# A change to a kernel

A Trainium2 kernel in Tile. Each change is traced through the code before it is run; then its result is given, and at the end why.

## The inputs

From the reference program:

~~~python
D_MODEL = 2048
BATCH = 1
SEQ = 256
DEPTH = 2
CHUNK = 64
Q_BLOCK = 128
N_MIXERS = 2
CONV_WIDTH = 31
N_HEADS = 16
QK_NOPE_DIM = 128
QK_ROPE_DIM = 64
V_HEAD_DIM = 128
Q_LORA_RANK = 512
KV_LORA_RANK = 512
D_FF = 4 * D_MODEL
ROPE_THETA = 10000.0
NORM_EPS = 1e-6
LN_EPS = 1e-5
N_CONV_LAYERS = (DEPTH + 1) // 2
N_MLA_LAYERS = DEPTH // 2
kernel_name = "hybrid_conformer_conv_mla_sqrelu_trunk"
_drawn_inputs = setup_inputs
def setup_inputs(seed: int = 0) -> dict:
    key = jax.random.key(seed)
    ks = iter(jax.random.split(key, 32))
    f32 = jnp.float32
    def dense(shape, fan_in):
        return jax.random.normal(next(ks), shape, f32) * (fan_in ** -0.5)
    def gain(shape):
        return 1.0 + 0.02 * jax.random.normal(next(ks), shape, f32)
    def bias(shape):
        return 0.02 * jax.random.normal(next(ks), shape, f32)
    Nc, Nm, D = N_CONV_LAYERS, N_MLA_LAYERS, D_MODEL
    x = jax.random.normal(next(ks), (BATCH, SEQ, D), f32)
    positions = jnp.broadcast_to(jnp.arange(SEQ, dtype=jnp.int32)[None, :], (BATCH, SEQ))
    return {
        "x": x,
        "positions": positions,
        "norm_mixer_g": gain((DEPTH, D)),
        "norm_mlp_g": gain((DEPTH, D)),
        "conv_w_pw1": dense((Nc, D, 2 * D), D),
        "conv_b_pw1": bias((Nc, 2 * D)),
        "conv_w_dw": dense((Nc, CONV_WIDTH, D), CONV_WIDTH),
        "conv_b_dw": bias((Nc, D)),
        "conv_ln_g": gain((Nc, D)),
        "conv_ln_b": bias((Nc, D)),
        "conv_w_pw2": dense((Nc, D, D), D),
        "conv_b_pw2": bias((Nc, D)),
        "mla_w_in": dense((Nm, D, Q_LORA_RANK + KV_LORA_RANK + QK_ROPE_DIM), D),
        "mla_q_norm_g": gain((Nm, Q_LORA_RANK)),
        "mla_kv_norm_g": gain((Nm, KV_LORA_RANK)),
        "mla_w_q_up": dense((Nm, Q_LORA_RANK, N_HEADS * (QK_NOPE_DIM + QK_ROPE_DIM)), Q_LORA_RANK),
        "mla_w_kv_up": dense((Nm, KV_LORA_RANK, N_HEADS * (QK_NOPE_DIM + V_HEAD_DIM)), KV_LORA_RANK),
        "mla_w_o": dense((Nm, N_HEADS * V_HEAD_DIM, D), N_HEADS * V_HEAD_DIM),
        "mlp_w1": dense((DEPTH, D, D_FF), D),
        "mlp_w2": dense((DEPTH, D_FF, D), D_FF),
        "final_norm_g": gain((D,)),
    }
def setup_inputs(seed=0):
    import zlib
    import numpy as np
    out = dict(_drawn_inputs(seed))
    spreads = {}
    factors = {'norm_mixer_g': 4.019,
     'conv_b_pw1': 4.105,
     'conv_ln_g': 3.94,
     'conv_ln_b': 4.626,
     'conv_b_pw2': 2.671,
     'mla_q_norm_g': 8.0,
     'mla_kv_norm_g': 8.0,
     'final_norm_g': 2.905}
    for name, (base, spread) in spreads.items():
        noise = np.random.default_rng([zlib.crc32(name.encode()), seed]).standard_normal(out[name].shape)
        drawn = base * np.exp(spread * noise) if base else spread * noise
        out[name] = __import__('jax').numpy.asarray(drawn.astype(out[name].dtype))
    for name, factor in factors.items():
        out[name] = (out[name] * factor).astype(out[name].dtype)
    return out
~~~

## The kernel

This version passes the check below. Parts that the changes do not touch are left out, as marked.

~~~python
import math
from contextlib import ExitStack
from fractions import Fraction
import concourse.bass as bass
import concourse.tile as tile
from concourse import mybir
from concourse._compat import with_exitstack
from concourse.masks import make_identity
F32 = mybir.dt.float32
F32R = mybir.dt.float32r
BF16 = mybir.dt.bfloat16
I32 = mybir.dt.int32
AF = mybir.ActivationFunctionType
ALU = mybir.AluOpType
AX = mybir.AxisListType
P = 128
D = 2048
KC = D // P
T = 2
S = T * P
FF = 4 * D
NB = 512
NNB = D // NB
W = 31
PAD = W - 1
H = 16
DN = 128
DR = 64
DV = 128
QR = 512
KR = 512
CHUNK = 64
HALVES = 2
PAD_CONST = 24
PAD_SMALL = 32
PAD_RIGHT = 48
PAD_KV = 8
PAD_O = 56
WB = 6
LOOK = WB // 2 - 1
LAST_PE = 22
SIDE = 2
LAST_SIDE = (3, 6, 4)
JOIN = 14
LEAD = 7
# ... lines 46 to 52 stand in the diff
LN_EPS = 1e-5
SCALE = (DN + DR) ** -0.5
NEG = -1.0e30
TWO_PI = 2.0 * math.pi
def two_pi_parts(n, bits=6):
    rest = Fraction("6.283185307179586476925286766559005768394338798750")
    parts, lsb = [], Fraction(1, 8)
    for _ in range(n):
        q = (rest // lsb) * lsb
        parts.append(float(q))
        rest -= q
        lsb /= 1 << bits
    return parts
PI_PARTS = two_pi_parts(9)
@with_exitstack
def trunk_kernel(
    ctx: ExitStack,
    tc: tile.TileContext,
    x: bass.AP,
    positions: bass.AP,
    norm_mixer_g: bass.AP,
    norm_mlp_g: bass.AP,
    conv_w_pw1: bass.AP,
    conv_b_pw1: bass.AP,
    conv_w_dw: bass.AP,
    conv_b_dw: bass.AP,
    conv_ln_g: bass.AP,
    conv_ln_b: bass.AP,
    conv_w_pw2: bass.AP,
    conv_b_pw2: bass.AP,
    mla_w_in: bass.AP,
    mla_q_norm_g: bass.AP,
    mla_kv_norm_g: bass.AP,
    mla_w_q_up: bass.AP,
    mla_w_kv_up: bass.AP,
    mla_w_o: bass.AP,
    mlp_w1: bass.AP,
    mlp_w2: bass.AP,
    final_norm_g: bass.AP,
    inv_freq: bass.AP,
    out: bass.AP,
):
    nc = tc.nc
    PSUM = bass.MemoryType.PSUM
    const = ctx.enter_context(tc.tile_pool(name="const", bufs=1))
    main = ctx.enter_context(tc.tile_pool(name="main", bufs=1))
    wpool = ctx.enter_context(tc.tile_pool(name="wpool", bufs=2))
    small = ctx.enter_context(tc.tile_pool(name="small", bufs=2))
    psum, psum_cx = {}, [ExitStack()]
    def repool(name, **banks):
        psum_cx[0].close()
        psum_cx[0] = ExitStack()
        psum.clear()
        for kind, n in banks.items():
            psum[kind] = psum_cx[0].enter_context(tc.tile_pool(name=kind + name, bufs=n, space=PSUM, reuse_waits="tile"))
    ctx.callback(lambda: psum_cx[0].close())
    const.tile([P, PAD_CONST], F32, name="pad_const")
    small.tile([P, PAD_SMALL], F32, tag="pad_small", name="pad_small", bufs=1)
    edge = ctx.enter_context(tc.tile_pool(name="edge", bufs=1, side="right"))
# ... lines 112 to 114 left out
    def nm(s):
        uid[0] += 1
        return f"{s}_{uid[0]}"
    def acc_tile():
        return psum["acc"].tile([P, NB], F32, tag="acc", name=nm("acc"))
    def tr_tile():
        return psum["tr"].tile([P, NB], F32, tag="tr", name=nm("tr")) if "tr" in psum else acc_tile()
    def load(srcs, nj):
        raw = wpool.tile([P, nj, sum(src.shape[-1] for src in srcs)], F32, tag="raw", name=nm("raw"), bufs=3)
        at = 0
        for src in srcs:
            nc.sync.dma_start(raw[:, :, at : at + src.shape[-1]], src)
            at += src.shape[-1]
        return raw
    def split_half(raw, h, eng):
        _, nj, cols = raw.shape
        js = slice(h * nj // 2, (h + 1) * nj // 2)
        hi = wpool.tile([P, nj // 2, cols], F32R, tag="hi", name=nm("hi"), bufs=WB)
        lo = wpool.tile([P, nj // 2, cols], F32R, tag="lo", name=nm("lo"), bufs=WB)
        nc.scalar.activation(hi, raw[:, js, :], AF.Copy)
        eng.tensor_tensor(lo, raw[:, js, :], hi.bitcast(F32), op=ALU.subtract)
        return hi, lo
    def split(raw, eng):
        half = raw.shape[1] // 2
        parts = [split_half(raw, h, eng) for h in range(2)]
        def at_j(j):
            hi, lo = parts[j // half]
            return hi[:, j % half, :], lo[:, j % half, :]
        return at_j
    def load_split(srcs, nj):
        return split(load(srcs, nj), nc.vector)
    def rows(w, k0, nk, c0, n):
        return w[k0 * P : (k0 + nk) * P, c0 : c0 + n].rearrange(
            "(j p) n -> p j n", p=P
        )
    def mm3(ps, sh, sl, mh, ml, start, stop):
        nc.tensor.matmul(ps, sh, mh, start=start, stop=False)
        nc.tensor.matmul(ps, sl, mh, start=False, stop=False)
        nc.tensor.matmul(ps, sh, ml, start=False, stop=stop)
    def hi_part(ps, hi, scale=1.0):
        nc.scalar.activation(hi, ps, AF.Copy, scale=scale)
    def lo_part(ps, hi, lo, scale=None):
        if scale is None:
            nc.vector.tensor_tensor(lo, ps, hi.bitcast(F32), op=ALU.subtract)
        else:
            nc.vector.scalar_tensor_tensor(
                out=lo, in0=ps, scalar=scale, in1=hi.bitcast(F32), op0=ALU.mult, op1=ALU.subtract
            )
    def rsqrt(ms, n, eps, name):
        v = small.tile([P, n], F32, tag=f"v{name}", name=nm("v"))
        y = small.tile([P, n], F32, tag=f"y{name}", name=nm("y"))
        t = small.tile([P, n], F32, tag=f"t{name}", name=nm("t"))
        nc.vector.tensor_scalar(v, ms, scalar1=eps, scalar2=None, op0=ALU.add)
        nc.scalar.activation(t, v, AF.Sqrt)
        nc.vector.reciprocal(y, t)
        nc.vector.scalar_tensor_tensor(out=t, in0=y, scalar=-0.5, in1=y, op0=ALU.mult, op1=ALU.mult)
        nc.vector.tensor_tensor(t, t, v, op=ALU.mult)
        nc.vector.scalar_tensor_tensor(out=y, in0=t, scalar=1.5, in1=y, op0=ALU.add, op1=ALU.mult)
        return y
    def warm(fn):
        w = small.tile([P, 1], F32, tag="warm", name=nm("warm"))
        nc.scalar.activation(w, ident[:, 0:1], fn)
    def keep_warm(src, n):
        pt = acc_tile()
        for i in range(n):
            nc.tensor.transpose(pt[:, i % 4 * P : (i % 4 + 1) * P], src, ident)
    def rms_rstd(ssq, n_parts, dim, name):
        ms = small.tile([P, T], F32, tag=f"ms{name}", name=nm("ms"))
        if n_parts > 1:
            nc.vector.tensor_reduce(ms, ssq, axis=AX.X, op=ALU.add)
            nc.vector.tensor_scalar(ms, ms, scalar1=1.0 / dim, scalar2=None, op0=ALU.mult)
        else:
            nc.vector.tensor_scalar(ms, ssq[:, :, 0], scalar1=1.0 / dim, scalar2=None, op0=ALU.mult)
        return rsqrt(ms, T, EPS, name)
    def to_T(src, k0, hi, lo, gain, pt=None):
        pt = pt if pt is not None else tr_tile()
        for j in range(2):
            for t in range(T):
                nc.tensor.transpose(
                    pt[:, j * S + t * P : j * S + (t + 1) * P],
                    src[:, t, (k0 + j) * P : (k0 + j + 1) * P],
                    ident,
                )
        ps = [pt[:, j * S : (j + 1) * S] for j in range(2)]
        for j in range(2):
            hi_part(ps[j], hi(k0 + j), gain[:, k0 + j : k0 + j + 1])
        for j in range(2):
            lo_part(ps[j], hi(k0 + j), lo(k0 + j), gain[:, k0 + j : k0 + j + 1])
    repool("c", acc=4, tr=1, sum=3)
    xs = main.tile([P, T, D], F32, name="xs")
    for h in range(2):
        for t in range(T):
            (nc.sync, nc.scalar)[t].dma_start(
                xs[:, t, h * (D // 2) : (h + 1) * (D // 2)],
                x[0, t * P : (t + 1) * P, h * (D // 2) : (h + 1) * (D // 2)],
# ... lines 210 to 214 left out
    def stage_rows(pool, srcs, queue):
        stage = pool.tile([P, P], F32, tag="stage", name=nm("stage"), bufs=6)
# ... lines 217 to 221 left out
    def turn(dst, stage):
        n = dst.shape[-1]
# ... lines 224 to 226 left out
    n_vecs, n_vecs2 = (sum(r for _, r in v) for v in (vec_rows, vec_rows2))
# ... lines 228 to 234 left out
    def right_pool(name, bufs):
        xt_cx[0].close()
        xt_cx[0] = ExitStack()
        return xt_cx[0].enter_context(tc.tile_pool(name=name, bufs=bufs, side="right", reuse_waits="tile"))
    ctx.callback(lambda: xt_cx[0].close())
    def open_xt(name):
        pool = right_pool(name, 1)
        xt[:] = [
            pool.tile([P, KC // NNB, 2 * S], F32R, name=nm("xt")) for _ in range(NNB)
        ]
    xhl = lambda k: xt[k // 4][:, k % 4, :]
    xh = lambda k: xhl(k)[:, :S]
    xl = lambda k: xhl(k)[:, S:]
    open_xt("xt0")
    scratch = main.tile([P, NB], F32, name="scratch")
    xh_kt = lambda k, t: xh(k)[:, t * P : (t + 1) * P]
    xl_kt = lambda k, t: xl(k)[:, t * P : (t + 1) * P]
    def residual_stage(last, gain, r_scale=None):
        ssq = small.tile([P, T, NNB], F32, tag="ssq", name=nm("ssq")) if last else None
        def add(n, ps, t):
            sl = slice(n * NB, (n + 1) * NB)
            if r_scale is None:
                nc.vector.tensor_tensor(xs[:, t, sl], ps[t], xs[:, t, sl], op=ALU.add)
            else:
                nc.vector.scalar_tensor_tensor(
                    out=xs[:, t, sl], in0=ps[t], scalar=r_scale[:, t : t + 1], in1=xs[:, t, sl],
                    op0=ALU.mult, op1=ALU.add,
                )
        def prepare(n, only=None):
            sl = slice(n * NB, (n + 1) * NB)
            if last:
                if gain is not None:
                    for j in range(2):
                        to_T(xs, 4 * n + 2 * j, xh, xl, gain)
                for t in range(T) if only is None else [only]:
                    nc.scalar.activation(scratch, xs[:, t, sl], AF.Square, accum_out=ssq[:, t, n : n + 1])
        return ssq, add, prepare
    def product_A(w, k_lo, nk, hi, lo, add, prepare, blocks=range(NNB), due=(), finish=None, before=None):
        due = list(due)
        for n in blocks:
            ps = [acc_tile() for _ in range(T)]
            n_end = 3 if finish is not None and n == blocks[-1] else 0
            wjs = []
            def products(u, t):
                for j in range(4):
                    k = 4 * u + j
                    mm3(ps[t], hi(k, t), lo(k, t), *wjs[u](j), k == 0, k == nk - 1)
            for u in range(nk // 4):
                wjs.append(load_split([rows(w, k_lo + 4 * u, 4, n * NB, NB)], 4))
                if u < nk // 4 - n_end:
                    for j in range(4):
                        k = 4 * u + j
                        for t in range(T):
                            mm3(ps[t], hi(k, t), lo(k, t), *wjs[u](j), k == 0, k == nk - 1)
                while due:
                    prepare(due.pop(0))
                if u == 0 and n_end:
                    before()
            if n_end:
                for t in range(T):
                    for u in range(nk // 4 - n_end, nk // 4):
                        products(u, t)
                    add(n, ps, t)
                    prepare(n, t)
                    finish(t)
            else:
                for t in range(T):
                    add(n, ps, t)
# ... lines 303 to 465 stand in the diff
        ln_g = vecs2[:, 0:KC]
        ln_b = vecs2[:, KC : 2 * KC]
        g_q = vecs2[:, 2 * KC : 2 * KC + QR // P]
        g_kv = vecs2[:, 2 * KC + QR // P :]
        NW = W * KC // 4
        w_dw = cv.tile([P, W * KC], F32, name="w_dw")
        vecs_rows = stage_rows(cv, vec_rows, nc.scalar)
        xn = cv.tile([P, T, D], F32, tag="tok", name="xn")
        b2 = cv.tile([P, D], F32, name="b2")
        cn = cv.tile([P, T, D], F32, tag="tok", name="cn")
        sh = cv.tile([P, KC, S], F32R, name="sh")
        sl_ = cv.tile([P, KC, S], F32R, name="sl_")
        stats = cv.tile([P, T, KC // 2, 6], F32, name="stats")
        UC = 2
        NU = UC * KC
        raws, wjs = {}, {}
        def conv_load(n):
            if n < NU:
                c, k = n // UC, n % UC * 8
                raws[n] = load(
                    [rows(conv_w_pw1[0], k, 8, c * P, P), rows(conv_w_pw1[0], k, 8, D + c * P, P)], 8
                )
            elif n < NU + KC // 2:
                raws[n] = load([rows(conv_w_pw2[0], 2 * (n - NU), 2, 0, 2 * NB)], 2)
        def conv_half(n, h):
            if n < NU + KC // 2:
                wjs[n, h] = split_half(raws[n], h, nc.gpsimd if 0 < n + h and (n, h) < (NU + 1, 1) else nc.vector)
        def conv_split(n):
            conv_half(n, 0)
            conv_half(n, 1)
        def conv_w(n, j):
            half = raws[n].shape[1] // 2
            hi, lo = wjs[n, j // half]
            return hi[:, j % half, :], lo[:, j % half, :]
        def conv_mm(c, k0, nk=4):
            for k in range(k0, k0 + nk):
                wh, wl = conv_w(UC * c + k // 8, k % 8)
                for b in range(2):
                    bs = slice(b * P, (b + 1) * P)
                    o = pss[c][b][:, :S]
                    nc.tensor.matmul(o, wh[:, bs], xh(k), start=k == 0, stop=False)
                    nc.tensor.matmul(o, wh[:, bs], xl(k), start=False, stop=False)
                    nc.tensor.matmul(o, wl[:, bs], xh(k), start=False, stop=k == KC - 1)
# ... lines 509 to 512 left out
        def sum_tile():
            return psum["sum"].tile([P, NB], F32, tag="sum", name=nm("sum"))
# ... lines 515 to 518 left out
        def glu(c):
            ub = ubs[c] = cv2.tile([P, PAD + S], F32, tag="ub", name=nm("ub"), bufs=3)
            (nc.vector if c == KC - 1 else nc.gpsimd).memset(ub[:, 0:PAD], 0.0)
            sg = cv2.tile([P, S], F32, tag="sg", name=nm("sg"), bufs=1)
            va, ga = pss.pop(c)
            nc.scalar.activation(sg, ga[:, :S], AF.Sigmoid, bias=b_pw1[:, KC + c : KC + c + 1])
            if c == KC - 1:
                nc.vector.scalar_tensor_tensor(
                    out=ub[:, PAD:], in0=va[:, :S], scalar=b_pw1[:, c : c + 1], in1=sg, op0=ALU.add, op1=ALU.mult
                )
            else:
                vb = cv2.tile([P, S], F32, tag="vb", name=nm("vb"), bufs=1)
                nc.scalar.activation(vb, va[:, :S], AF.Identity, bias=b_pw1[:, c : c + 1])
                nc.gpsimd.tensor_tensor(ub[:, PAD:], vb, sg, op=ALU.mult)
        def product(c, w):
            pr = cv2.tile([P, S], F32, tag="tp", name=nm("tp"), bufs=sum(LAST_SIDE))
            nc.scalar.activation(pr, ubs[c][:, w : w + S], AF.Copy, scale=tap(c, w))
            return pr
        def diag(c, w):
            dg = cv2.tile([P, P], F32, tag="dg", name=nm("dg"), bufs=LAST_PE)
            nc.scalar.activation(dg, ident, AF.Copy, scale=tap(c, w))
            return dg
        dgs, last_sum, turns = [], [], {}
        def last_products(w0, w1):
            for w in range(w0, w1):
# ... lines 544 to 546 left out
        def start_sum(c):
# ... lines 548 to 554 left out
            else:
                pcs[c] = acc_tile()[:, :S]
                o = sum_tile()[:, :S]
                last_sum.append(o)
# ... lines 559 to 562 left out
            left[c] = list(range(w + n, W))
            left[c].insert(min(JOIN, len(left[c]) - 1), None)
        def side_sum(c):
            ps = sides[c]
            step = 1
            while step < len(ps):
                for i in range(0, len(ps) - step, 2 * step):
                    nc.gpsimd.tensor_tensor(ps[i], ps[i], ps[i + step], op=ALU.add)
                step *= 2
        def dve_tap(c):
            w = left[c].pop(0)
            out = pcs[c]
            if w is None:
                nc.vector.tensor_tensor(out, out, sides[c][0], op=ALU.add)
                return
            if c == KC - 1 and w == LAST_PE + n_side(c):
                nc.vector.tensor_scalar(
                    out, ubs[c][:, w : w + S], scalar1=tap(c, w), scalar2=b_dw[:, c : c + 1],
                    op0=ALU.mult, op1=ALU.add,
                )
                return
            if not left[c]:
                if c == KC - 1:
                    half = cv2.tile([P, S], F32, tag="half", name=nm("half"), bufs=1)
                    nc.vector.scalar_tensor_tensor(
                        out=half, in0=ubs[c][:, w : w + S], scalar=tap(c, w), in1=out, op0=ALU.mult, op1=ALU.add
                    )
                    nc.vector.tensor_tensor(ca_part(c), last_sum[0], half, op=ALU.add)
                    return
                out = ca_part(c)
            nc.vector.scalar_tensor_tensor(
                out=out, in0=ubs[c][:, w : w + S], scalar=tap(c, w), in1=pcs[c], op0=ALU.mult, op1=ALU.add
            )
        def dve_taps(c, fill):
            n, last = 0, turns.get("last")
            lead = 0 if c in (0, KC - 1) else LEAD
            while sum(len(v) for v in left.values()) > rest(c):
# ... lines 600 to 613 left out
                last = turns["last"] = k
# ... lines 615 to 641 left out
        for i in range(4):
            w_rows.append(cv.tile([P, P], F32, tag="stage", name=nm("stage"), bufs=6))
# ... lines 644 to 648 left out
        with tc.manual_schedule():
# ... lines 650 to 654 left out
            for h in range(2):
                hs = slice(h * D // 2, (h + 1) * D // 2)
# ... lines 657 to 782 left out
            for m in range(NP):
# ... lines 784 to 787 left out
                for j in range(2):
                    k = 2 * m + j
                    wh, wl = conv_w(NU + m, j)
                    for b in range(2):
                        bs = slice(b * NB, (b + 1) * NB)
# ... lines 793 to 799 left out
                sl = slice(i * NB, (i + 1) * NB)
                nc.vector.tensor_tensor(xs[:, t, sl], xs[:, t, sl], b2[:, sl], op=ALU.add)
        ssq, add, prepare = residual_stage(True, g_mlp[0])
# ... lines 803 to 806 left out
    HR = DR // 2
    with tc.tile_pool(name="rt", bufs=1, reuse_waits="tile") as rt:
# ... lines 809 to 817 left out
        MAGIC = 1.5 * 2.0**23
# ... lines 819 to 822 left out
        def turns(dst, src, unit):
            nc.vector.tensor_scalar(
                dst, src, scalar1=1.0 / (TWO_PI * unit), scalar2=MAGIC, op0=ALU.mult, op1=ALU.add
# ... lines 826 to 857 left out
    ssq = mlp(0, ssq, g_mix[1])
    with ExitStack() as cx:
        at = cx.enter_context(tc.tile_pool(name="at", bufs=1, reuse_waits="tile"))
        at2 = cx.enter_context(tc.tile_pool(name="at2", bufs=2, reuse_waits="tile"))
        def rope(dst, src, t, nh, eng):
            a, b = src[:, :, 0:HR], src[:, :, HR:DR]
            cb = cos[:, t : t + 1, :].broadcast_to([P, nh, HR])
            sb = sin[:, t : t + 1, :].broadcast_to([P, nh, HR])
# ... lines 866 to 872 left out
        HG = 4
# ... lines 874 to 878 left out
        units, pieces = [], {}
        def unit(key, srcs, shape):
# ... lines 881 to 889 left out
        def q_units(g):
            hs = slice(g * HG, (g + 1) * HG)
# ... lines 892 to 906 left out
        raws, parts = {}, {}
        def u_load(n):
            if n < len(units):
                srcs, shape = units[n]
                raw = raws[n] = wpool.tile(shape, F32, tag="raw", name=nm("raw"), bufs=3)
# ... lines 912 to 919 left out
        def w_at(key, j):
            n = pieces[key]
            half = units[n][1][1] // 2
            hi, lo = parts[n, j // half]
# ... lines 924 to 974 left out
            return [gp[0].tile([P, HG, S], F32R, tag=tag + c, name=nm(tag + c)) for c in "hl"]
# ... lines 976 to 978 left out
        def kv_piece(g, i, c):
            key = ("kvu", g, i)
# ... lines 981 to 986 left out
            if c < 2:
                o = po[:, :S]
                ns = slice(c * (DN + DV), c * (DN + DV) + DN)
                for j in range(NJ):
                    wh, wl = w_at(key, j)
# ... lines 992 to 995 left out
            else:
# ... lines 997 to 999 left out
                for j in range(NJ):
                    wh, wl = (a.rearrange("p (h n) -> p h n", h=2)[:, :, DN:] for a in w_at(key, j))
                    mm3(o, kvh[:, j, ts], kvl[:, j, ts], wh, wl, j == 0, j == NJ - 1)
                nc.vector.tensor_copy(vvs[g][:, t, 2 * i * DV : 2 * (i + 1) * DV], po[:, : 2 * DV])
        def qn_piece(g, i):
            key = ("qn", g)
# ... lines 1006 to 1011 left out
            for j in range(NJ):
                wh, wl = w_at(key, j)
# ... lines 1014 to 1017 left out
        def qp_piece(g, t):
            key = ("qp", g)
# ... lines 1020 to 1022 left out
            for j in range(NJ):
                wh, wl = w_at(key, j)
# ... lines 1025 to 1029 left out
            hl = qps[g, t] = at2.tile([P, HG, 2, DR], F32R, tag="qhl", name=nm("qhl"))
# ... lines 1031 to 1043 left out
        def qp_turn(g, m):
# ... lines 1045 to 1054 left out
            hs = slice(2 * m, 2 * m + 2)
# ... lines 1056 to 1115 left out
        def o_piece(k):
# ... lines 1117 to 1120 left out
            wh, wl = w_at(("o", m), j)
            for b in range(2):
                bs = slice(b * NB, (b + 1) * NB)
                for t in range(T):
                    mm3(ps_o[b][t], oh_kt(k, t), ol_kt(k, t), wh[:, bs], wl[:, bs], k == 0, k == H - 1)
        with tc.manual_schedule():
# ... lines 1127 to 1133 left out
            ps = [[acc_tile() for _ in range(2)] for _ in range(T)]
            for k in range(KC):
# ... lines 1136 to 1140 left out
                wh, wl = w_at(("kv", u), j)
# ... lines 1142 to 1150 left out
            ps = [acc_tile() for _ in range(T)]
            for k in range(KC):
# ... lines 1153 to 1156 left out
                wh, wl = w_at(("q", u), j)
# ... lines 1158 to 1212 left out
            for g in range(NG):
                for i in range(HG):
                    h = g * HG + i
                    n = -(-len(work) // (HG - i))
                    todo, work = work[:n], work[n:]
# ... lines 1218 to 1245 left out
        ssq, add, prepare = residual_stage(True, g_mlp[1])
# ... lines 1247 to 1255 left out
    def gained(t, n):
        sl = slice(n * NB, (n + 1) * NB)
        nc.vector.tensor_tensor(xs[:, t, sl], xs[:, t, sl], fin["g"][:, sl], op=ALU.mult)
    def finish(ssq, t):
        v = small.tile([P, 1], F32, tag="msf", name=nm("ms"))
        w = small.tile([P, 1], F32, tag="wsf", name=nm("ws"))
        y = small.tile([P, 1], F32, tag="ysf", name=nm("ys"))
        q = small.tile([P, 1], F32, tag="qsf", name=nm("qs"))
        n = NNB - 1
        nc.vector.scalar_tensor_tensor(
            out=part[t], in0=ssq[:, t, n : n + 1], scalar=1.0 / D, in1=part[t], op0=ALU.mult, op1=ALU.add
        )
        n = NNB - 2
        nc.vector.tensor_scalar(v, ssq[:, t, n : n + 1], scalar1=1.0 / D, scalar2=part[t], op0=ALU.mult, op1=ALU.add)
        nc.scalar.activation(w, v, AF.Sqrt)
        nc.vector.reciprocal(y, w)
        nc.vector.scalar_tensor_tensor(out=q, in0=y, scalar=v, in1=y, op0=ALU.mult, op1=ALU.mult)
        nc.vector.tensor_scalar(q, q, scalar1=-0.5, scalar2=1.5, op0=ALU.mult, op1=ALU.add)
        nc.vector.tensor_tensor(y, y, q, op=ALU.mult)
        for n in range(NNB):
            ob = xs[:, t, n * NB : (n + 1) * NB]
            if n >= NNB // 2:
                nc.vector.scalar_tensor_tensor(
                    out=ob, in0=ob, scalar=y, in1=fin["g"][:, n * NB : (n + 1) * NB], op0=ALU.mult, op1=ALU.mult
                )
            else:
                nc.scalar.activation(ob, ob, AF.Copy, scale=y)
            nc.sync.dma_start(out[0, t * P : (t + 1) * P, n * NB : (n + 1) * NB], ob)
    part = []
    def before(ssq):
        for t in range(T):
            m = small.tile([P, 1], F32, tag="msp", name=nm("msp"))
            nc.vector.tensor_reduce(m, ssq[:, t, : NNB // 2], axis=AX.X, op=ALU.add)
            nc.vector.tensor_scalar(m, m, scalar1=1.0 / D, scalar2=EPS, op0=ALU.mult, op1=ALU.add)
            part.append(m)
            for n in range(NNB // 2):
                gained(t, n)
# ... lines 1293 to 1298 left out
def kernel(**inputs):
# ... lines 1300 to 1306 left out
    for name, a in given.items():
        arrays[f"in_{name}"] = a
        args.append(nc.dram_tensor(f"in_{name}", a.shape, mybir.dt.from_np(a.dtype), kind="ExternalInput").ap())
    args.append(nc.dram_tensor("out_0", (1, S, D), F32, kind="ExternalOutput").ap())
# ... lines 1311 to 1314 left out
~~~

## The check

Each version is built for the chip and then run in the instruction-level simulator with its race detector on. The run must end, and the outputs must be finite and agree with the reference within bounds. A version can fail by a data race, a semaphore race, a deadlock, NaN or inf, wrong values, a read of memory that it has not written, or a refusal by the build. The simulator fills memory that was never written with NaN and refuses most reads of bytes that still belong to an earlier tile. Tile gives a tile its slot at its first write; tiles of one tag take their slots in the order in which the code first writes them, while other ready work may be reordered; a deadlock over slots is found when the kernel is built. The race detector takes semaphore waits and drains, with what follows from them, as order. Queue order serves between TensorE's matmuls and transposes, except in the row-tile case below; on another engine it does not order a compute instruction's write after an earlier compute instruction's read, whatever the distance. It also counts as data races, when nothing orders them, two engines on one PSUM bank and 32-partition quadrant, reads included; two matmuls from different row tiles of one tiling mode into one bank and quadrant; and two Pool instructions in which different Q7 cores both read or both write the same 16 partitions, the cores being counted from each operand's start partition. A wait on an engine's compute instruction covers its earlier compute instructions. Most reads of SBUF or PSUM bytes last written under another tensor's name are refused, padding included.

## Change 1, to the kernel above

~~~diff
--- before.py
+++ after.py
@@ -46,7 +46,7 @@
 REST = (16, 18, 22)
 LAST_REST = (20, 17, 0)
 FILL_AT = (5, 15)
-SEVENS = (0, 2, 4, 6, 8, 10, 12)
+SEVENS = (1, 3, 5, 7, 9, 11, 12)
 N_WARM = 14
 N_WARM_LN = (8, 26, 14)
 EPS = 1e-6
@@ -303,163 +303,270 @@
                 due.append(n)
         while due:
             prepare(due.pop(0))
-    def split_part(src, eng):
-        _, nj, cols = src.shape
-        hi = wpool.tile([P, nj, cols], F32R, tag="hi", name=nm("hi"), bufs=WB)
-        lo = wpool.tile([P, nj, cols], F32R, tag="lo", name=nm("lo"), bufs=WB)
-        nc.scalar.activation(hi, src, AF.Copy)
-        eng.tensor_tensor(lo, src, hi.bitcast(F32), op=ALU.subtract)
-        return hi, lo
     NPAIR = FF // P // HALVES // 2
-    seven = lambda p: p in SEVENS
-    LAST_SEVEN = max(p for p in range(NPAIR) if seven(p))
+    LAST_SEVEN = max(SEVENS)
+    N_SEVEN = len(SEVENS)
     A11, A22, A12, S3, S1, S2, S4 = range(7)
-    def down(w, k_lo, hs, xs_add, prepare, pre, mp, finish=None, before=None):
-        for n2 in range(NNB // 2):
+    class Unit:
+        def __init__(self, src, nj, chunks):
+            self.src, self.nj, self.chunks = src, nj, chunks
+    class Chunk:
+        def __init__(self, prep, run, after=(), flush=False):
+            self.prep, self.run, self.after, self.flush = prep, run, after, flush
+    def hi_lo(n):
+        return [wpool.tile([P, n, NB], F32R, tag=c, name=nm(c), bufs=WB) for c in ("hi", "lo")]
+    def split_into(parts, src):
+        nc.scalar.activation(parts[0], src, AF.Copy)
+        nc.vector.tensor_tensor(parts[1], src, parts[0].bitcast(F32), op=ALU.subtract)
+    def stream(units, todo):
+        raws, parts, late = {}, {}, []
+        def start(u):
+            if u < len(units):
+                raws[u] = load([units[u].src], units[u].nj)
+        chunks = [(u, c) for u, unit in enumerate(units) for c in range(len(unit.chunks))]
+        done = [0]
+        def prep():
+            n = done[0]
+            if n == len(chunks):
+                return
+            done[0] += 1
+            u, c = chunks[n]
+            held = late[:]
+            late.clear()
+            if units[u].chunks[c].flush:
+                while held:
+                    held.pop(0)()
+            more = units[u].chunks[c].prep(raws[u], parts.setdefault(u, {}))
+            if more is not None:
+                late.append(more)
+            for fn in held:
+                fn()
+            if c == units[u].last_read:
+                start(u + 3)
+        for u in range(3):
+            start(u)
+        for n, (u, c) in enumerate(chunks):
+            while done[0] < min(n + WB, len(chunks)):
+                prep()
+                if todo:
+                    todo.pop(0)()
+            if done[0] == len(chunks):
+                while late:
+                    late.pop(0)()
+            chunk = units[u].chunks[c]
+            chunk.run(parts[u])
+            todo += chunk.after
+        while todo:
+            todo.pop(0)()
+    def mlp(layer, ssq, next_gain, finish=None, before=None, last_w1=None):
+        w1, w2 = mlp_w1[layer], mlp_w2[layer]
+        units, nkh = [], FF // P // HALVES
+        r2 = small.tile([P, T], F32, tag="r2", name=nm("r2"))
+        made_stage, pre = [], []
+        def up_unit(hs, c0, u, ps, after):
+            def chunk(h):
+                def prep(raw, parts):
+                    parts[h] = hi_lo(2)
+                    split_into(parts[h], raw[:, 2 * h : 2 * h + 2, :])
+                def run(parts):
+                    if not ps:
+                        ps.extend(acc_tile() for _ in range(4))
+                    wh, wl = parts.pop(h)
+                    for j in range(2):
+                        k = 4 * u + 2 * h + j
+                        for b in range(4):
+                            bs = slice(b * P, (b + 1) * P)
+                            nc.tensor.matmul(ps[b], wh[:, j, bs], xhl(k), start=k == 0, stop=False)
+                            nc.tensor.matmul(ps[b][:, :S], wl[:, j, bs], xh(k), start=False, stop=k == KC - 1)
+                return Chunk(prep, run, after if h == 1 else [])
+            unit = Unit(rows(w1, 4 * u, 4, c0, NB), 4, [chunk(h) for h in range(2)])
+            unit.last_read = 1
+            return unit
+        def up_steps(mp, hs, p, ps, b2):
+            held = {}
+            def square():
+                v = mp.tile([P, 2, S], F32, tag="v", name=nm("v"), bufs=2)
+                for b in range(2):
+                    nc.scalar.activation(v[:, b, :], ps[2 * b2 + b][:, S:], AF.Copy)
+                for b in range(2):
+                    nc.vector.tensor_tensor(v[:, b, :], ps[2 * b2 + b][:, :S], v[:, b, :], op=ALU.add)
+                if p in SEVENS:
+                    f = mp.tile([P, 8, P], F32, tag="W", name=nm("W"), bufs=1)
+                    nc.vector.scalar_tensor_tensor(
+                        out=f[:, 0:4, :].rearrange("p (b t) n -> p b (t n)", b=2), in0=v, scalar=0.0, in1=v,
+                        op0=ALU.max, op1=ALU.mult,
+                    )
+                    nc.gpsimd.tensor_tensor(
+                        f[:, 4:6, :], f[:, 0:1, :].broadcast_to([P, 2, P]), f[:, 1:3, :], op=ALU.subtract
+                    )
+                    nc.gpsimd.tensor_tensor(f[:, 6, :], f[:, 1, :], f[:, 5, :], op=ALU.subtract)
+                    nc.gpsimd.tensor_tensor(f[:, 7, :], f[:, 3, :], f[:, 6, :], op=ALU.subtract)
+                    held["src"], shape, tag, n = f[:, 1:8, :], [P, 7, P], "s", N_SEVEN
+                else:
+                    nc.vector.scalar_tensor_tensor(out=v, in0=v, scalar=0.0, in1=v, op0=ALU.max, op1=ALU.mult)
+                    held["src"], shape, tag, n = v, [P, 2, S], "g", NPAIR - N_SEVEN
+                held["hl"] = [mp.tile(shape, F32R, tag=tag + c, name=nm(tag + c), bufs=n) for c in "hl"]
+            def part():
+                hs[p] = held["hl"]
+                split_into(hs[p], held["src"])
+            return square, part
+        def down_units(mp, hs, hf, n2):
+            last = hf == HALVES - 1
+            if last and not made_stage:
+                made_stage.append(residual_stage(True, next_gain, r2))
+            nssq, _, prepare = made_stage[0] if last else (None, None, None)
             na, nb = 2 * n2, 2 * n2 + 1
             banks, seen = {}, set()
             outs = {(1, nb): "P2", (1, na): "Q3", (0, nb): "P4", (0, na): "Q0"}
+            tail = last and n2 == NNB // 2 - 1 and finish is not None
+            kept = []
+            def xs_add(n, src, t):
+                sl = slice(n * NB, (n + 1) * NB)
+                nc.vector.scalar_tensor_tensor(
+                    out=xs[:, t, sl], in0=src, scalar=r2[:, t : t + 1], in1=xs[:, t, sl], op0=ALU.mult, op1=ALU.add
+                )
             def mm(name, sh, sl, mh, ml, stop):
                 if name not in banks:
                     banks[name] = acc_tile()
                 mm3(banks[name], sh, sl, mh, ml, name not in seen, stop)
                 seen.add(name)
-            def plain(p, parts, n, t):
-                for k in range(2):
-                    wh, wl = parts[k]
-                    gh, gl = (a[:, k, t * P : (t + 1) * P] for a in hs[p])
-                    bs = slice((n - na) * NB, (n - na + 1) * NB)
-                    mm(outs[t, n], gh, gl, wh[:, 0, bs], wl[:, 0, bs], p == NPAIR - 1 and k == 1)
+            def plain(p, k, part, n, t):
+                gh, gl = (a[:, k, t * P : (t + 1) * P] for a in hs[p])
+                bs = n - na
+                mm(outs[t, n], gh, gl, part[0][:, bs, :], part[1][:, bs, :], p == NPAIR - 1 and k == 1)
             def early():
                 s1, s5 = (mp.tile([P, NB], F32, tag="v", name=nm("v"), bufs=2) for _ in range(2))
                 uv = mp.tile([P, 2, NB], F32, tag="W", name=nm("W"), bufs=1)
                 u, v = uv[:, 0, :], uv[:, 1, :]
-                nc.scalar.activation(s1, banks["P1"], AF.Copy)
-                nc.scalar.activation(s5, banks["Q5"], AF.Copy)
-                nc.vector.tensor_tensor(u, s1, banks["Q6"], op=ALU.subtract)
-                nc.vector.tensor_tensor(v, u, banks["Q7"], op=ALU.subtract)
-                xs_add(nb, s1, 1)
-                xs_add(nb, v, 0)
-                nc.gpsimd.tensor_tensor(u, s5, u, op=ALU.subtract)
-                nc.gpsimd.tensor_tensor(v, s5, v, op=ALU.subtract)
-                xs_add(na, u, 1)
-                xs_add(na, v, 0)
-            last = finish is not None and n2 == NNB // 2 - 1
-            kept = []
-            for p in range(NPAIR):
-                raw = load([rows(w, k_lo + 2 * p, 2, na * NB, 2 * NB)], 2)
-                if seven(p):
-                    x = raw.rearrange("p j (b n) -> p (j b) n", b=2)
-                    tt = mp.tile([P, 2, NB], F32, tag="T", name=nm("T"), bufs=1)
-                    nc.vector.tensor_tensor(tt, x[:, 0:1, :].broadcast_to([P, 2, NB]), x[:, 1:3, :], op=ALU.add)
-                    one = split_part(x[:, 1:2, :], nc.vector)
-                    t13 = split_part(tt, nc.vector)
-                    for i in range(2):
-                        nc.vector.tensor_tensor(tt[:, i, :], tt[:, 0, :], x[:, 2 + i, :], op=ALU.add)
-                    two = split_part(x[:, 2:4, :], nc.vector)
-                    t24 = split_part(tt, nc.vector)
-                    gh, gl = hs[p]
-                    for name, f, part, i in (
-                        ("P1", A11, one, 0), ("Q5", S1, t13, 0), ("Q7", S3, t13, 1), ("Q6", S2, t24, 0),
-                        ("P4", A22, t24, 1), ("P2", A12, two, 1), ("Q3", S4, two, 0),
-                    ):
-                        mm(name, gh[:, f, :], gl[:, f, :], part[0][:, i, :], part[1][:, i, :],
-                           p == LAST_SEVEN and name in ("P1", "Q5", "Q6", "Q7"))
-                    if p == LAST_SEVEN:
-                        early()
-                else:
-                    parts = [split_half(raw, h, nc.vector) for h in range(2)]
-                    if last and p > LAST_SEVEN:
-                        kept.append((p, parts))
-                    else:
-                        for t in range(T):
-                            for n in (na, nb):
-                                plain(p, parts, n, t)
-                    if p > LAST_SEVEN and pre:
-                        prepare(pre.pop(0))
-            if last:
-                before()
+                def first():
+                    nc.scalar.activation(s1, banks["P1"], AF.Copy)
+                    nc.scalar.activation(s5, banks["Q5"], AF.Copy)
+                    nc.vector.tensor_tensor(u, s1, banks["Q6"], op=ALU.subtract)
+                    nc.vector.tensor_tensor(v, u, banks["Q7"], op=ALU.subtract)
+                def second():
+                    xs_add(nb, s1, 1)
+                    xs_add(nb, v, 0)
+                    nc.gpsimd.tensor_tensor(u, s5, u, op=ALU.subtract)
+                    nc.gpsimd.tensor_tensor(v, s5, v, op=ALU.subtract)
+                def third():
+                    xs_add(na, u, 1)
+                    xs_add(na, v, 0)
+                return [first, second, third]
+            def end():
+                for t, n in ((0, nb), (1, nb), (1, na), (0, na)):
+                    xs_add(n, banks[outs[t, n]], t)
+                if last:
+                    pre.extend((prepare, n) for n in (na, nb))
+            def finale():
+                before(nssq)
                 for t in range(T):
                     for n in (nb, na):
                         for p, parts in kept:
-                            plain(p, parts, n, t)
+                            for k in range(2):
+                                plain(p, k, parts[k], n, t)
                         xs_add(n, banks[outs[t, n]], t)
                         prepare(n, t)
-                    finish(t)
-            else:
-                for t, n in ((0, nb), (1, nb), (1, na), (0, na)):
-                    xs_add(n, banks[outs[t, n]], t)
-                pre += [na, nb]
-        if finish is None:
-            while pre:
-                prepare(pre.pop(0))
-    def mlp(layer, ssq, next_gain, finish=None, before=None, last_w1=None):
+                    finish(nssq, t)
+            def next_prepare():
+                if pre:
+                    fn, n = pre.pop(0)
+                    fn(n)
+            def plain_unit(p):
+                def chunk(k):
+                    def prep(raw, parts):
+                        parts[k] = hi_lo(2)
+                        split_into(parts[k], raw[:, k, :].rearrange("p (b n) -> p b n", b=2))
+                    def run(parts):
+                        if tail and p > LAST_SEVEN:
+                            if k == 0:
+                                kept.append((p, parts))
+                            if p == NPAIR - 1 and k == 1:
+                                finale()
+                            return
+                        for t in range(T):
+                            for n in (na, nb):
+                                plain(p, k, parts[k], n, t)
+                    after = []
+                    if k == 1 and LAST_SEVEN < p < NPAIR - 1:
+                        after = [next_prepare]
+                    if k == 1 and p == NPAIR - 1 and not tail:
+                        after = after + [end]
+                    return Chunk(prep, run, after)
+                return [chunk(k) for k in range(2)], 1
+            def seven_unit(p):
+                x, tt = [], []
+                gh_gl = lambda f: (a[:, f, :] for a in hs[p])
+                def run(names):
+                    def fn(parts):
+                        for name, f, key, i in names:
+                            part = parts[key]
+                            mm(name, *gh_gl(f), part[0][:, i, :], part[1][:, i, :],
+                               p == LAST_SEVEN and name in ("P1", "Q5", "Q6", "Q7"))
+                    return fn
+                def one(raw, parts):
+                    x.append(raw.rearrange("p j (b n) -> p (j b) n", b=2))
+                    tt.append(mp.tile([P, 2, NB], F32, tag="T", name=nm("T"), bufs=1))
+                    parts["one"] = hi_lo(1)
+                    nc.vector.tensor_tensor(
+                        tt[0], x[0][:, 0:1, :].broadcast_to([P, 2, NB]), x[0][:, 1:3, :], op=ALU.add
+                    )
+                    split_into(parts["one"], x[0][:, 1:2, :])
+                def two(raw, parts):
+                    parts["two"] = hi_lo(2)
+                    split_into(parts["two"], x[0][:, 2:4, :])
+                def t13(raw, parts):
+                    parts["t13"] = hi_lo(2)
+                    split_into(parts["t13"], tt[0])
+                    for i in range(2):
+                        nc.vector.tensor_tensor(tt[0][:, i, :], tt[0][:, 0, :], x[0][:, 2 + i, :], op=ALU.add)
+                def t24(raw, parts):
+                    parts["t24"] = hi_lo(2)
+                    return lambda: split_into(parts["t24"], tt[0])
+                return [
+                    Chunk(one, run([("P1", A11, "one", 0)]), flush=True),
+                    Chunk(two, run([("Q3", S4, "two", 0), ("P2", A12, "two", 1)])),
+                    Chunk(t13, run([("Q5", S1, "t13", 0), ("Q7", S3, "t13", 1)])),
+                    Chunk(
+                        t24, run([("Q6", S2, "t24", 0), ("P4", A22, "t24", 1)]),
+                        [lambda: todo_early()] if p == LAST_SEVEN else [],
+                    ),
+                ], 2
+            def todo_early():
+                todo[:0] = early()
+            made = []
+            for p in range(NPAIR):
+                chunks, last_read = seven_unit(p) if p in SEVENS else plain_unit(p)
+                unit = Unit(rows(w2, hf * nkh + 2 * p, 2, na * NB, 2 * NB), 2, chunks)
+                unit.last_read = last_read
+                made.append(unit)
+            return made
         with ExitStack() as cx:
             mp = cx.enter_context(tc.tile_pool(name=f"mp{layer}", bufs=1, reuse_waits="tile"))
-            nkh = FF // P // HALVES
-            r2 = small.tile([P, T], F32, tag="r2", name=nm("r2"))
-            nssq = None
+            todo = []
+            def norm():
+                r = rms_rstd(ssq, NNB, D, "n")
+                nc.vector.tensor_tensor(r2, r, r, op=ALU.mult)
             for hf in range(HALVES):
-                hs = []
+                hs = {}
                 for g in range(nkh // 4):
-                    ps = [acc_tile() for _ in range(4)]
-                    c0 = (hf * nkh + 4 * g) * P
+                    ps = []
                     for u in range(KC // 4):
-                        wj = load_split([rows(mlp_w1[layer], 4 * u, 4, c0, NB)], 4)
-                        for j in range(4):
-                            k = 4 * u + j
-                            wh, wl = wj(j)
-                            for b in range(4):
-                                bs = slice(b * P, (b + 1) * P)
-                                nc.tensor.matmul(ps[b], wh[:, bs], xhl(k), start=k == 0, stop=False)
-                                nc.tensor.matmul(ps[b][:, :S], wl[:, bs], xh(k), start=False, stop=k == KC - 1)
-                    for b2 in range(2):
-                        p = 2 * g + b2
-                        v = mp.tile([P, 2, S], F32, tag="v", name=nm("v"), bufs=2)
-                        for b in range(2):
-                            o = ps[2 * b2 + b]
-                            nc.scalar.activation(v[:, b, :], o[:, S:], AF.Copy)
-                            nc.vector.tensor_tensor(v[:, b, :], o[:, :S], v[:, b, :], op=ALU.add)
-                        if seven(p):
-                            f = mp.tile([P, 8, P], F32, tag="W", name=nm("W"), bufs=1)
-                            nc.vector.scalar_tensor_tensor(
-                                out=f[:, 0:4, :].rearrange("p (b t) n -> p b (t n)", b=2), in0=v, scalar=0.0, in1=v,
-                                op0=ALU.max, op1=ALU.mult,
-                            )
-                            nc.gpsimd.tensor_tensor(
-                                f[:, 4:6, :], f[:, 0:1, :].broadcast_to([P, 2, P]), f[:, 1:3, :], op=ALU.subtract
-                            )
-                            nc.gpsimd.tensor_tensor(f[:, 6, :], f[:, 1, :], f[:, 5, :], op=ALU.subtract)
-                            nc.gpsimd.tensor_tensor(f[:, 7, :], f[:, 3, :], f[:, 6, :], op=ALU.subtract)
-                            src, shape, tag = f[:, 1:8, :], [P, 7, P], "s"
-                            n_tag = sum(seven(q) for q in range(NPAIR))
-                        else:
-                            nc.vector.scalar_tensor_tensor(out=v, in0=v, scalar=0.0, in1=v, op0=ALU.max, op1=ALU.mult)
-                            src, shape, tag = v, [P, 2, S], "g"
-                            n_tag = sum(not seven(q) for q in range(NPAIR))
-                        gh, gl = (
-                            mp.tile(shape, F32R, tag=tag + c, name=nm(tag + c), bufs=n_tag) for c in "hl"
-                        )
-                        nc.scalar.activation(gh, src, AF.Copy)
-                        nc.vector.tensor_tensor(gl, src, gh.bitcast(F32), op=ALU.subtract)
-                        hs.append((gh, gl))
-                if hf == 0:
-                    r = rms_rstd(ssq, NNB, D, "n")
-                    nc.vector.tensor_tensor(r2, r, r, op=ALU.mult)
-                if hf == HALVES - 1 and last_w1 is not None:
-                    last_w1()
-                nssq, _, prepare = residual_stage(hf == HALVES - 1, next_gain, r2)
-                def xs_add(n, src, t):
-                    sl = slice(n * NB, (n + 1) * NB)
-                    nc.vector.scalar_tensor_tensor(
-                        out=xs[:, t, sl], in0=src, scalar=r2[:, t : t + 1], in1=xs[:, t, sl], op0=ALU.mult, op1=ALU.add
-                    )
-                down(
-                    mlp_w2[layer], hf * nkh, hs, xs_add, prepare if hf == HALVES - 1 else lambda *a: None, [], mp,
-                    finish=(lambda t: finish(nssq, t)) if finish is not None and hf == HALVES - 1 else None,
-                    before=lambda: before(nssq),
-                )
-            return nssq
+                        after = []
+                        if u == KC // 4 - 1:
+                            (sa, pa), (sb, pb) = (up_steps(mp, hs, 2 * g + b2, ps, b2) for b2 in range(2))
+                            after = [sa, sb, pa, pb]
+                            if g == nkh // 4 - 1 and hf == 0:
+                                after.append(norm)
+                            if g == nkh // 4 - 1 and hf == HALVES - 1 and last_w1 is not None:
+                                after.append(last_w1)
+                        units.append(up_unit(hs, (hf * nkh + 4 * g) * P, u, ps, after))
+                for n2 in range(NNB // 2):
+                    units += down_units(mp, hs, hf, n2)
+            with tc.manual_schedule():
+                stream(units, todo)
+            for fn, n in pre:
+                fn(n)
+            return made_stage[0][0]
     with ExitStack() as cx:
         cv = cx.enter_context(tc.tile_pool(name="cv", bufs=1, reuse_waits="tile"))
         cv2 = cx.enter_context(tc.tile_pool(name="cv2", bufs=2, reuse_waits="tile"))
~~~

### Trace

1. Hunks in order.
- `SEVENS` becomes (1, 3, 5, 7, 9, 11, 12). There are still seven entries, and pairs 13, 14 and 15 remain plain after the last one.
- `split_part` goes. `Unit`, `Chunk`, `hi_lo`, `split_into` and `stream` arrive, using wpool tags `raw` (3 slots) and `hi`/`lo` (6 slots).
- `down` is replaced by `down_units`, which builds closures over the acc banks P1..Q7 and Q0, mp tags `v`, `W`, `T`, and the lists `pre`, `kept` and `todo`.
- `mlp` now builds one list of units and streams it under `tc.manual_schedule()`. The norm, `last_w1`, squares, early sums, end sums and prepares become deferred items in `todo`.

2. Do shapes and space hold? NPAIR = 8192/128/2/2 = 16. The `s` tiles take 7 × 3584 B per hi or lo and the `g` tiles 9 × 2048 B, both as before. `raw` is [P,4,512] or [P,2,1024], 8 KiB each. `hi_lo(2)` is 4 KiB, the size of the old halves. Nothing grows.

3. Do the `hi`/`lo` slots rotate safely? Before chunk n runs, `while done[0] < min(n + WB, len(chunks))` preps up to n+5. At n=0, chunks 0..5 fill six slots. At n=1, chunk 6 takes chunk 0's slot, whose matmuls are already emitted. For a t24 chunk m whose next chunk does not flush, the write is held until after chunk m+1's split. Both occur before run m-4 and after run m-5, so m+1 and m take the slots of m-6 and m-5. The order of first writes is consistent and no cycle appears.

4. Does `T` with one slot survive 11 followed by 12? Chunk "one" of 12 has `flush=True`, so the held `split_into(parts["t24"], tt[0])` of 11 is emitted before the new tile's first write. For 9, then 10 plain, then 11, the held split comes with the first chunk of 10. This is safe.

5. Does a raw slot get overwritten early? In a seven unit `last_read` is 2, and t13 is the last chunk reading `x[0]`. t24 reads only `tt[0]`. Plain and up units read raw last in chunk 1. `start(u + 3)` follows each of those reads in the code, so the reload has the release it needs.

6. Can the banks run out at a group boundary? After an up group, `after = [sa, sb, pa, pb]`, with one popped per prep and one prep per chunk. The next group's first run comes after `sa` and takes the other four of the eight banks that one down block needs (P1, Q5, Q6, Q7, P4, P2, Q3, Q0). The first down block starts with pair 0 plain, taking four banks. P1 is first needed at pair 1, after `sb` has read its banks. The `repool` line giving the count is left out. The demand is eight, as it was in `down`.

7. Hand run of `todo` in a middle block (n2=0, more units to come).
- t24 of 12 runs and adds `todo_early`.
- Before (13,0), the pop runs `todo_early`, which inserts first, second and third.
- Before (13,1) first is popped, before (14,0) second, before (14,1) third.
- Before (15,0) and (15,1) the two `next_prepare` items are popped. `pre` is empty then, so they do nothing.
- After (15,1) `end` is appended, and it is popped before the next block's first run.

So the drain matches, and for the last half `pre` now holds `(prepare, 0)` and `(prepare, 1)`.

8. The same run in the last block of a stream, with L chunks. Pairs 13, 14 and 15 are exactly the last six chunks, so (13,0) is n = L-6 and t24 of 12 is n = L-7. At n = L-7 done reaches L-1, and the run then appends `todo_early`. At n = L-6 one prep brings done to L, and one pop runs `todo_early`, leaving [first, second, third]. From n = L-5 on, min(n+6, L) = L and the while body is not entered. The only `todo.pop` in the loop sits inside that body, and the branch `if done[0] == len(chunks)` drains only `late`. Nothing more is popped until `while todo` after the for loop.

9. Does that hurt the first layer, where finish is None? The runs of 13..15 only accumulate into banks already open. Afterwards the list [first, second, third, next_prepare, next_prepare, end] runs in order, and then `for fn, n in pre`. The prepares of blocks 0 and 1 use finished xs, and `first` has read four banks before `to_T` needs acc tiles. That is harmless.

10. And in the tail, where finish is given? The call site is left out, but `finish` and `before` taking ssq match only this use. `tail` is true for hf=1, n2=1. The runs of (13,0)..(15,0) only append to `kept`. The run of (15,1) calls `finale()` directly from within the for loop. At that moment `todo` is [first, second, third, next_prepare, next_prepare], and none of these has been emitted.

11. What does `finale` read first? `before(nssq)` issues `nc.vector.tensor_reduce(m, ssq[:, t, : NNB // 2], ...)`. The only writer of this ssq is the `accum_out=ssq[:, t, n : n + 1]` inside `prepare`. `prepare(0)` and `prepare(1)` sit in `pre`, and only `next_prepare` or the closing `for fn, n in pre` calls them. Could the `next_prepare` items of n2=0 have done so? By step 7 they were popped before `end` filled `pre`. The ssq tile is new in `residual_stage(True, next_gain, r2)`, so no byte of columns 0 and 1 has been written under its name. The old `down` called `prepare(pre.pop(0))` inline at pairs 13 and 14, ahead of `before()`.

12. Further damage from the same cause: `second` and `third` add the P1, Q5, Q6 and Q7 results to xs only after `finish` has squared, scaled and sent xs to `out`. The values would be wrong even with ssq written. This comes later than the read in step 11.

13. Weighing. Slot rotation, raw reuse, `T` and the group boundaries close. The tail does not: the list of deferred work stops draining exactly at the last six chunks, and the finale runs ahead of it. Under the manual schedule this order is certain. The first fault met is the reduce over ssq columns that nothing wrote. Wrong values would be its consequence, ranked below. The forecast is a read of unwritten memory.

Verdict before the run: it reads memory that it has not written, or goes out of bounds (chance of passing: 4 in 100).

### Result

The version read memory that it had not written, or went out of bounds.

~~~text
RuntimeError: Attempt to read data for sbuf tensor ssq_2015_12583 (id: 1721) accessed memory that's potentially conflicting with
  - ssq_476_3871 (line 253, id: 411)
~~~

## Trying a fix

Step 11 found it: ssq_2015_12583 (id 1721), likely the second mlp's ssq, is read by the reduce in `before` while `prepare(0)` and `prepare(1)` still wait. Its slot last held ssq_476_3871 (id 411, line 253). Step 8's stalled drain in `stream` needs one pop per remaining chunk.

~~~diff
--- before.py
+++ after.py
@@ -354,4 +354,6 @@
                 while late:
                     late.pop(0)()
+                if todo:
+                    todo.pop(0)()
             chunk = units[u].chunks[c]
             chunk.run(parts[u])
~~~

In the last six chunks the pops are `todo_early` and `first`, then `second`, `third`, and each `next_prepare` one chunk after its append. The list is empty before (15,1) calls `finale`, so ssq columns 0 and 1 are written. In the first layer the prepares of blocks 0 and 1 run inside the loop, where `first` has freed four banks for `to_T`. No tile is added. The left-out `last_w1` and call sites remain the risk. Chance of passing: 85 in 100.

The patched version passed the check.

The pass confirms that the drain was the fault. The patch cures it and keeps the deferred list: only `todo_early` and `first` share L-6. The forecast's "each `next_prepare` one chunk after its append" is false for the first, appended after L-5's run and popped at L-3. By the code, emptying `todo` at the head of `finale` would also do; that was not run. The risk named for `last_w1` and the call sites rested on left-out lines. The patched version was not run on a chip.

## Why change 1 failed

The deciding rule is the checker's: most reads of SBUF or PSUM bytes last written under another tensor's name are refused, this one included. The message names two tiles and no instruction; that the reader is the reduce in `before` comes from the code. Before the change, `down` called `early()` and `prepare(pre.pop(0))` inline, ahead of `before()`.

A chip would be harmed (not run): the reduce takes stale sums, and `finish` issues the output DMAs before `second` and `third` add their products to xs.

The trace in hindsight. The forecast before the run was right. Steps 8, 10 and 11 decided it.

Step 13 is false in "stops draining exactly at the last six chunks". One pop still occurs at L-6, as step 8 says; five chunks, L-5 to L-1, go without. Step 12 is false in "`finish` has squared": the `AF.Square` is in `prepare`, while `finish` scales and sends. Its second fault, the late xs additions, is real, and the patched version does not have it, since `second` runs at L-5 and `third` at L-4.

Step 6 rested on the left-out `repool` count and step 10 on a left-out call site. The pass of the patched version bears both out for the simulator.

To carry over. When inline work becomes a deferred list drained once per prefetch step, run the last prefetch-depth chunks by hand and check that everything the final inline consumer reads has left the list before it is called.
